# Retention chunk products (keys by values, scores by values) moved from fp32 operands to split F32R high and low operands

A Trainium2 kernel in raw Bass, reviewed for correctness before it was run.

## The reference

~~~python
import jax, jax.numpy as jnp
from jax import lax
import numpy as np
D_MODEL = 1024
BATCH = 1
SEQ = 1024
DEPTH = 2
DEC_BATCH = 1
DEC_SEQ = 64
PAST_LEN = 128
CHUNK = 64
D_CONV = D_MODEL
CONV_W = 3
RET_HEADS = 4
RET_DK = D_MODEL // 8
RET_DV = D_MODEL // 4
D_QK = RET_HEADS * RET_DK
D_RV = RET_HEADS * RET_DV
IN_SIZES = (D_CONV, D_CONV, D_CONV, D_CONV, D_QK, D_QK, D_RV, D_RV, D_MODEL, D_MODEL)
D_IN = sum(IN_SIZES)
ROPE_BASE = 10000.0
EPS = 1e-6
kernel_name = "gated_shortconv_retention_stream_step"
def rmsnorm(x, g):
    xf = x.astype(jnp.float32)
    y = xf * lax.rsqrt(jnp.mean(xf * xf, axis=-1, keepdims=True) + EPS)
    return (y * g.astype(jnp.float32)).astype(x.dtype)
def head_norm(o):
    return o * lax.rsqrt(jnp.mean(o * o, axis=-1, keepdims=True) + EPS)
def rotary(x, pos):
    half = RET_DK // 2
    inv = 1.0 / (ROPE_BASE ** (jnp.arange(half, dtype=jnp.float32) / half))
    ang = pos.astype(jnp.float32)[:, None] * inv[None, :]
    cos = jnp.cos(ang)[None, :, None, :]
    sin = jnp.sin(ang)[None, :, None, :]
    xf = x.astype(jnp.float32)
    x1, x2 = xf[..., :half], xf[..., half:]
    return jnp.concatenate([x1 * cos - x2 * sin, x1 * sin + x2 * cos], axis=-1)
def retention_chunk(q, k, v, s_prev, log_gamma):
    L = q.shape[2]
    idx = jnp.arange(L, dtype=jnp.float32)
    rel = idx[:, None] - idx[None, :]
    lg = log_gamma[:, None, None]
    decay = jnp.where(rel >= 0, jnp.exp(lg * jnp.maximum(rel, 0.0)), 0.0)
    scores = jnp.einsum('bhid,bhjd->bhij', q, k) * decay[None]
    o = jnp.einsum('bhij,bhjv->bhiv', scores, v)
    q_dec = jnp.exp(log_gamma[:, None] * (idx + 1.0))[None, :, :, None]
    o = o + jnp.einsum('bhid,bhdv->bhiv', q, s_prev) * q_dec
    k_dec = jnp.exp(log_gamma[:, None] * (L - 1.0 - idx))[None, :, :, None]
    s_new = (jnp.exp(log_gamma * L)[None, :, None, None] * s_prev
             + jnp.einsum('bhjd,bhjv->bhdv', k * k_dec, v))
    return o, s_new
def retention(q, k, v, s_prev, log_gamma):
    Bn, T = q.shape[0], q.shape[1]
    q, k, v = (a.transpose(0, 2, 1, 3) for a in (q, k, v))
    if T <= CHUNK:
        o, s = retention_chunk(q, k, v, s_prev, log_gamma)
    else:
        n = T // CHUNK
        def to_chunks(a):
            return a.reshape(Bn, RET_HEADS, n, CHUNK, a.shape[-1]).transpose(2, 0, 1, 3, 4)
        def body(s, qkv):
            qc, kc, vc = qkv
            oc, s_next = retention_chunk(qc, kc, vc, s, log_gamma)
            return s_next, oc
        s, oc = lax.scan(body, s_prev, (to_chunks(q), to_chunks(k), to_chunks(v)))
        o = oc.transpose(1, 2, 0, 3, 4).reshape(Bn, RET_HEADS, T, RET_DV)
    return o.transpose(0, 2, 1, 3), s
def mixer_layer(x, conv_buf, s_prev, pos, g, w_in, conv_w, w_a, w_r, w_o, log_gamma):
    Bn, T, _ = x.shape
    h = rmsnorm(x, g)
    p = h @ w_in
    split_at = np.cumsum(IN_SIZES)[:-1].tolist()
    hc, b, c, z_a, q, k, v, z_r, g_a, g_r = jnp.split(p, split_at, axis=-1)
    u = c * hc
    u_pad = jnp.concatenate([conv_buf.astype(u.dtype), u], axis=1)
    conv = (conv_w[0] * u_pad[:, 0:T] + conv_w[1] * u_pad[:, 1:T + 1]
            + conv_w[2] * u_pad[:, 2:T + 2])
    a = ((b * conv) * jax.nn.silu(z_a)) @ w_a
    new_buf = u_pad[:, -(CONV_W - 1):]
    qr = rotary(q.reshape(Bn, T, RET_HEADS, RET_DK), pos)
    kr = rotary(k.reshape(Bn, T, RET_HEADS, RET_DK), pos) * (RET_DK ** -0.5)
    vr = v.reshape(Bn, T, RET_HEADS, RET_DV).astype(jnp.float32)
    o, s_new = retention(qr, kr, vr, s_prev.astype(jnp.float32), log_gamma)
    o = head_norm(o).astype(x.dtype).reshape(Bn, T, D_RV)
    r = (o * jax.nn.silu(z_r)) @ w_r
    merged = jax.nn.sigmoid(g_a) * a + jax.nn.sigmoid(g_r) * r
    return x + merged @ w_o, new_buf, s_new
def setup_inputs(seed: int = 0) -> dict:
    key = jax.random.key(seed)
    ks = jax.random.split(key, 12)
    f32 = jnp.float32
    x_prompt = jax.random.normal(ks[0], (BATCH, SEQ, D_MODEL), f32)
    x_sample = jax.random.normal(ks[1], (DEC_BATCH, DEC_SEQ, D_MODEL), f32)
    state_conv = jax.random.normal(ks[2], (DEPTH, DEC_BATCH, CONV_W - 1, D_CONV), f32)
    state_ret = 0.5 * jax.random.normal(ks[3], (DEPTH, DEC_BATCH, RET_HEADS, RET_DK, RET_DV), f32)
    norm_g = 1.0 + 0.02 * jax.random.normal(ks[4], (DEPTH, D_MODEL), f32)
    w_in = jax.random.normal(ks[5], (DEPTH, D_MODEL, D_IN), f32) * D_MODEL ** -0.5
    conv_w = jax.random.normal(ks[6], (DEPTH, CONV_W, D_CONV), f32) * CONV_W ** -0.5
    w_a = jax.random.normal(ks[7], (DEPTH, D_CONV, D_MODEL), f32) * D_CONV ** -0.5
    w_r = jax.random.normal(ks[8], (DEPTH, D_RV, D_MODEL), f32) * D_RV ** -0.5
    w_o = jax.random.normal(ks[9], (DEPTH, D_MODEL, D_MODEL), f32) * D_MODEL ** -0.5
    final_g = 1.0 + 0.02 * jax.random.normal(ks[10], (D_MODEL,), f32)
    return {"x_prompt": x_prompt, "x_sample": x_sample, "state_conv": state_conv,
            "state_ret": state_ret, "norm_g": norm_g, "w_in": w_in, "conv_w": conv_w,
            "w_a": w_a, "w_r": w_r, "w_o": w_o, "final_g": final_g}
def reference(x_prompt, x_sample, state_conv, state_ret, norm_g, w_in, conv_w, w_a, w_r, w_o, final_g):
    log_gamma = jnp.log(1.0 - 2.0 ** (-5.0 - jnp.arange(RET_HEADS, dtype=jnp.float32)))
    Bp, Tp = x_prompt.shape[0], x_prompt.shape[1]
    Ts = x_sample.shape[1]
    pos_p = jnp.arange(Tp, dtype=jnp.int32)
    pos_s = PAST_LEN + jnp.arange(Ts, dtype=jnp.int32)
    buf_p0 = jnp.zeros((Bp, CONV_W - 1, D_CONV), x_prompt.dtype)
    s_p0 = jnp.zeros((Bp, RET_HEADS, RET_DK, RET_DV), jnp.float32)
    xp, xs = x_prompt, x_sample
    conv_p, ret_p, conv_s, ret_s = [], [], [], []
    for l in range(DEPTH):
        xp, bp, sp = mixer_layer(xp, buf_p0, s_p0, pos_p, norm_g[l], w_in[l], conv_w[l],
                                 w_a[l], w_r[l], w_o[l], log_gamma)
        xs, bs, ss = mixer_layer(xs, state_conv[l], state_ret[l], pos_s, norm_g[l], w_in[l],
                                 conv_w[l], w_a[l], w_r[l], w_o[l], log_gamma)
        conv_p.append(bp)
        ret_p.append(sp)
        conv_s.append(bs)
        ret_s.append(ss)
    y_prompt = rmsnorm(xp, final_g)
    y_sample = rmsnorm(xs, final_g)
    return (y_prompt, y_sample, jnp.stack(conv_p), jnp.stack(ret_p), jnp.stack(conv_s), jnp.stack(ret_s))
_drawn_inputs = setup_inputs
def setup_inputs(seed=0):
    import zlib
    import numpy as np
    out = dict(_drawn_inputs(seed))
    spreads = {}
    factors = {}
    for name, (base, spread) in spreads.items():
        noise = np.random.default_rng([zlib.crc32(name.encode()), seed]).standard_normal(out[name].shape)
        drawn = base * np.exp(spread * noise) if base else spread * noise
        out[name] = __import__('jax').numpy.asarray(drawn.astype(out[name].dtype))
    for name, factor in factors.items():
        out[name] = (out[name] * factor).astype(out[name].dtype)
    return out
~~~

## The kernel before

This version passed the check below.

Parts that the change does not touch are left out, as marked.

~~~python
import concourse.bass as bass
from concourse import mybir
from contextlib import ExitStack
F32 = mybir.dt.float32
F32R = mybir.dt.float32r
ALU = mybir.AluOpType
ACT = mybir.ActivationFunctionType
ds = bass.ds
P = 128
D = 1024
KT = D // P
SEQ, DEC, PAST = 1024, 64, 128
LAYERS = 2
HEADS, DK, DV = 4, 128, 256
CHUNK = 128
NCH = SEQ // CHUNK
SAMP = SEQ
TAIL = SAMP + DEC
COLS = TAIL + 4
U_SAMP = SEQ + 2
BANK = 512
THIRD = COLS // 3
LAST = TAIL - 2 * THIRD
EPS = 1e-6
OPEN = 1
Y_POOL = (2, 5)
Y_DVE = (0, 1, 3, 4, 6, 7, 8)
HC, B_, C_, ZA, Q_, K_, V_, ZR, GA, GR = 0, 1024, 2048, 3072, 4096, 4608, 5120, 6144, 7168, 8192
WL = 96
UL = 120
BL = 52
W_GR, W_A, W_AG, W_O = 32, 40, 72, 88
U_GR, U_A, U_AG, U_O = 56, 64, 96, 112
MASK, KDEC, KDECS, OA_, OB_, G128, G64 = 0, 128, 129, 130, 131, 132, 133
NHC = 134
PG, PW, PF, PS = 0, 16, 64, 72
NPAR = 104
def build(nc, x_prompt, x_sample, state_conv, state_ret, norm_g, w_in, conv_w, w_a, w_r, w_o, final_g,
          rope_c, head_c, ident_c, y_prompt, y_sample, conv_p, ret_p, conv_s, ret_s, x_keep):
    with ExitStack() as ctx:
        base = (nc.sbuf_base + 63) // 64 * 64
        size = 212 * 1024 - 5 * 1024
        at = [0]
        def place(name, shape, dtype, offset=None):
            n = 4
            for s in shape[1:]:
                n *= s
            if dtype == mybir.dt.bfloat16:
                n //= 2
            if offset is None:
                offset = at[0]
                at[0] += (n + 31) // 32 * 32
            return nc.alloc_sbuf_tensor_at(name, shape, dtype, offset=base + offset), (offset + n + 31) // 32 * 32
        TILE = COLS * 4
        act_hi, _ = place("act_hi", [P, KT, COLS], F32R)
        act_lo, _ = place("act_lo", [P, KT, COLS], F32R)
        y_rows, _ = place("y_rows", [P, NCH + 1, D], F32, offset=0)
        row_squares, _ = place("row_squares", [P, NCH + 1, D], mybir.dt.bfloat16, offset=0)
        r_at = at[0]
        r, _ = place("r", [P, KT, COLS], F32)
        x_rows, _ = place("x_rows", [P, NCH, D], F32, offset=r_at)
        area = at[0]
        at[0] += 2 * KT * TILE
        x, _ = place("x", [P, KT, COLS], F32, offset=area)
        prod_hi, e = place("prod_hi", [P, KT, COLS], F32R, offset=area)
        prod_lo, _ = place("prod_lo", [P, KT, COLS], F32R, offset=e)
        g_rows, _ = place("g_rows", [P, D], F32, offset=area + KT * TILE)
        o_hi, e = place("o_hi", [P, 2, COLS], F32R, offset=area)
        o_lo, e = place("o_lo", [P, 2, COLS], F32R, offset=e)
        S, e = place("S", [P, NCH + 2, DV], F32, offset=e)
        V, e = place("V", [P, NCH + 1, DV], F32, offset=e)
        K, e = place("K", [P, NCH + 1, DK], F32, offset=e)
        rstd_row, _ = place("rstd_row", [P, COLS], F32, offset=e)
        assert e >= area + KT * TILE
        Pr, e = place("Pr", [P, NCH + 1, CHUNK], F32, offset=e)
        kT, _ = place("kT", [P, COLS], F32, offset=e)
        zs, e = place("zs", [P, 2, COLS], F32, offset=e)
        rope, e = place("rope", [P, 2, COLS], F32, offset=e)
        qT, e = place("qT", [P, COLS], F32, offset=e)
        junk = []
        for c in range(4):
            t, e2 = place(f"junk{c}", [P, DV], mybir.dt.bfloat16, offset=e if c < 3 else None)
            junk.append(t)
            e = e2 if c < 3 else e
        assert e <= area + 2 * KT * TILE
        w_raw = [place(f"w_raw{s}", [P, D], F32)[0] for s in range(2)]
        w_hi = [place(f"w_hi{s}", [P, D], F32R)[0] for s in range(2)]
        w_lo = [place(f"w_lo{s}", [P, D], F32R)[0] for s in range(2)]
        T0, _ = place("T0", [P, COLS], F32)
        t1_at = at[0]
        U, _ = place("U", [P, COLS + 4], F32)
        par_rows, _ = place("par_rows", [P, P], F32, offset=t1_at + 64)
        T1 = U[:, 2:2 + COLS]
        ident, _ = place("ident", [P, P], F32)
        ones, _ = place("ones", [P, P], F32)
        par, _ = place("par", [P, NPAR], F32)
        hc, _ = place("hc", [P, NHC], F32)
        conv_keep, _ = place("conv_keep", [P, 2, 2, KT], F32)
        sums, _ = place("sums", [P, 9], F32)
# ... lines 100 to 105 left out
        I = ident[:, :]
        ps = ctx.enter_context(nc.psum_tensor("ps", [P, 8, BANK], F32))
# ... lines 108 to 120 left out
        def sem(name):
            return ctx.enter_context(nc.semaphore(name))
# ... lines 123 to 145 left out
        ssq_added = sem("ssq_added")
        norm_summed = sem("norm_summed")
        norm_part = sem("norm_part")
        mean_ready = sem("mean_ready")
        norm_power = sem("norm_power")
        diag_ready = sem("diag_ready")
        rstd_spread = sem("rstd_spread")
        rstd_copied = sem("rstd_copied")
        normed = sem("normed")
        xg_hi_ready = sem("xg_hi_ready")
        xg_ready = sem("xg_ready")
        xg_read = sem("xg_read")
        h_hi_ready = sem("h_hi_ready")
        h_ready = sem("h_ready")
        x_stored = [sem(f"x_stored{g}") for g in range(4)]
        x_loaded = [sem(f"x_loaded{g}") for g in range(4)]
        rope_loaded = sem("rope_loaded")
        head_loaded = sem("head_loaded")
        state_loaded = sem("state_loaded")
        states_stored = sem("states_stored")
        swapped = sem("swapped")
        swapped_sin = sem("swapped_sin")
        rotated = sem("rotated")
        roped = sem("roped")
        z_gate = sem("z_gate")
        scanned = sem("scanned")
        sample_state = sem("sample_state")
        o_squared = sem("o_squared")
        o_mean = sem("o_mean")
        o_power = sem("o_power")
        o_rstd = sem("o_rstd")
        sample_copied = sem("sample_copied")
        o_hi_ready = sem("o_hi_ready")
        o_split = sem("o_split")
        r_cleared = sem("r_cleared")
        r_gated = sem("r_gated")
        conv_kept = sem("conv_kept")
        conv_stored = sem("conv_stored")
        u_ready = sem("u_ready")
        conv_first = sem("conv_first")
        conv_second = sem("conv_second")
        conv_third = sem("conv_third")
        a_gate = sem("a_gate")
        a_product = sem("a_product")
        a_hi_ready = sem("a_hi_ready")
        a_split = sem("a_split")
        merged = sem("merged")
        m_hi_ready = sem("m_hi_ready")
        m_split = sem("m_split")
# ... lines 195 to 209 left out
        def _(sp):
# ... lines 211 to 214 left out
            sp.dma_start(T0[0:DEC, 0:D], x_sample[0]).then_inc(rows_loaded[NCH], 16)
            def load(n, s, src, shape_k, first=False):
                if not first:
                    sp.wait_ge(weights_split, n - 1)
# ... lines 219 to 354 left out
        def _(act):
# ... lines 356 to 362 left out
            for c in range(NCH + 1):
# ... lines 364 to 367 left out
                if c % 2 == 0 and c < NCH:
                    act.wait_ge(rows_turned, c + 1)
                    a, n = chunk_cols(c)
                    nc.scalar.activation(x[:, :, a:a + n], psf[:, 0:KT * n].rearrange("p (k n) -> p k n", k=KT),
                                         ACT.Copy).then_inc(x_cols_act, 1)
            act.wait_ge(x_cols_dve, 5)
            act.wait_ge(rows_squared, NCH + 1)
            act.wait_ge(params_turned, 1)
            nc.scalar.activation(par[:, :], ps[:, 6, 0:NPAR], ACT.Copy).then_inc(params_ready, 1)
            act.wait_ge(params_ready, 1)
            def square(l, m):
                act.wait_ge(ssq_added, l * KT + m + OPEN)
                nc.scalar.activation(T0[:, :], x[:, ds(m, 1), :].rearrange("p a n -> p (a n)"), ACT.Square).then_inc(squared, 1)
            def copy_rstd(k):
                act.wait_ge(rstd_spread, k * 2 + 1)
                nc.scalar.activation(rstd_row[:, 0:SEQ], small, ACT.Copy).then_inc(rstd_copied, 1)
                act.wait_ge(rstd_spread, k * 2 + 2)
                nc.scalar.activation(rstd_row[:, SEQ:COLS], ps[:, 6, 0:COLS - SEQ], ACT.Copy).then_inc(rstd_copied, 1)
            def output_high(b):
                act.wait_ge(small_read, b + 1 + OPEN)
                nc.scalar.activation(o_hi[:, :, SAMP:TAIL], T1s, ACT.Copy).then_inc(o_hi_ready, 1)
                for v in range(2):
                    act.wait_ge(small_read, b + v + 2 + OPEN)
                    nc.scalar.activation(o_hi[:, v, 0:SEQ], T1[:, 0:SEQ], ACT.Copy).then_inc(o_hi_ready, 1)
            def head(l, h):
                _, u2, bb = head_bases(l, h)
# ... lines 394 to 397 left out
                def unit(j):
                    act.wait_ge(unit_done, u2 * 2 + j + 1 + OPEN)
                def batch(b):
                    act.wait_ge(small_done, b + 1)
                def swap(j, scale):
                    unit(j)
                    turn = T1 if first and j else T0[:, :]
                    if not (first and j):
                        act.wait_ge(roped, n * 2 + j + OPEN)
                    nc.scalar.activation(cols(turn[0:64, :]), slot(j)[64:128], ACT.Copy, scale=scale).then_inc(swapped, 1)
                act.wait_ge(small_read, bb + OPEN)
                act.dma_start(hc[:, :], head_c[ds(h, 1)].rearrange("a p n -> (a p) n")).then_inc(head_loaded, 16)
                if first:
                    copy_rstd(l)
                    swap(0, DK ** -0.5)
                    for m in range(KT):
                        act.wait_ge(normed, l * KT + m + 1)
                        if m < KT - 1:
                            act.wait_ge(xg_read, l * (KT - 1) + m + 1)
                        else:
                            unit(1)
                        nc.scalar.activation(act_hi[:, m, :], x[:, m, :], ACT.Copy).then_inc(h_hi_ready, 1)
                    act.wait_ge(h_ready, l * KT + KT)
                act.wait_ge(states_stored, n * 32 + OPEN)
                act.dma_start(S[:, NCH + 1, :], state_ret[ds(l, 1), 0, ds(h, 1)].rearrange("a b p n -> (a b p) n")).then_inc(state_loaded, 16)
                if not first:
                    output_high(bb)
                    swap(0, DK ** -0.5)
                swap(1, 1.0)
                batch(b0 + B_KT)
                act.wait_ge(head_loaded, n * 16 + 16)
                nc.scalar.activation(K[:, 0:NCH, :], small_k, ACT.Identity, scale=hc[:, KDEC:KDEC + 1]).then_inc(small_read, 1)
                for v, t in enumerate((T0[:, :], T1)):
                    unit(uv + v)
                    if v == 0:
                        act.wait_ge(roped, n * 2 + 2 + OPEN)
                    else:
                        act.wait_ge(o_split, n * 3 + OPEN)
                    nc.scalar.activation(cols(t), slot(v), ACT.Copy).then_inc(slot_read[v], 1)
                    batch(b0 + B_V0 + v)
                    nc.scalar.activation(V[:, 0:NCH, v * P:(v + 1) * P], small_k, ACT.Copy).then_inc(small_read, 1)
                batch(b0 + B_X)
                nc.scalar.activation(K[0:DEC, NCH, :], k_s, ACT.Identity, scale=hc[0:DEC, KDECS:KDECS + 1])
                nc.scalar.activation(V[0:DEC, NCH, :], v_s, ACT.Copy).then_inc(sample_copied, 1)
                unit(uv + 2)
                nc.scalar.activation(cols(zs[:, 0, :]), slot(0), ACT.Sigmoid).then_inc(z_gate, 1)
                batch(b0 + B_S)
                nc.scalar.activation(junk[0][0:DEC, :], small_v[0:DEC, 2, :], ACT.Square, accum_out=sums[0:DEC, 8:9]).then_inc(o_squared, 1)
                for g in range(2):
                    batch(b0 + B_OA + g)
                    for c in range(4):
                        i = nc.scalar.activation(junk[c][:, :], small_v[:, c, :], ACT.Square, accum_out=sums[:, 4 * g + c:4 * g + c + 1])
                    i.then_inc(o_squared, 1)
                    if g == 0:
                        unit(uv + 3)
                        nc.scalar.activation(cols(zs[:, 1, :]), slot(1), ACT.Sigmoid).then_inc(z_gate, 1)
                act.wait_ge(sample_state, n + 1)
                act.dma_start(ret_p[ds(l, 1), 0, ds(h, 1)].rearrange("a b p n -> (a b p) n"), S[:, NCH - 1, :]).then_inc(states_stored, 16)
                act.dma_start(ret_s[ds(l, 1), 0, ds(h, 1)].rearrange("a b p n -> (a b p) n"), S[:, NCH, :]).then_inc(states_stored, 16)
            with act.Fori(0, LAYERS) as l:
                act.wait_ge(unit_done, l * UL + OPEN)
                for m in range(KT):
                    act.wait_ge(slot_read[m % 2], l * (UL // 2) + OPEN)
                    nc.scalar.activation(act_hi[:, m, :], x[:, m, :], ACT.Copy,
                                         scale=par[:, ds(l * KT + m + PG, 1)]).then_inc(xg_hi_ready, 1)
                head(l, 0)
                with act.Fori(1, HEADS) as h:
                    head(l, h)
                output_high(l * BL + BL - 3)
                for j in range(2):
                    act.wait_ge(unit_done, l * UL + U_GR - 8 + j + 1 + OPEN)
                    act.wait_ge(o_split, (l * HEADS + HEADS) * 3 + OPEN)
                    nc.scalar.activation(cols((T0[:, :], T1)[j]), slot(j), ACT.Sigmoid).then_inc(slot_read[j], 1)
                with act.Fori(1, KT // 2) as i:
                    for j in range(2):
                        act.wait_ge(unit_done, l * UL + U_GR + i * 2 + j + 1 + OPEN)
                        act.wait_ge(r_gated, l * KT + i * 2 + j + OPEN)
                        nc.scalar.activation(cols((T0[:, :], T1)[j]), slot(j), ACT.Sigmoid).then_inc(slot_read[j], 1)
                act.wait_ge(r_gated, l * KT + KT + OPEN)
                act.wait_ge(states_stored, (l + 1) * (32 * HEADS) + OPEN)
                with act.Fori(0, KT) as m:
# ... lines 479 to 481 left out
                    act.wait_ge(a_split, t + OPEN)
                    nc.scalar.activation(cols(T0[:, :]), slot(0), ACT.Copy).then_inc(slot_read[0], 1)
                    act.wait_ge(u_ready, t + 1)
                    own = par[:, ds(l * 24 + m + (PW + 16), 1)]
                    nc.scalar.activation(T0[:, 0:SEQ], T1[:, 0:SEQ], ACT.Identity, scale=own)
                    nc.scalar.activation(T0[:, SAMP:TAIL], T1[:, U_SAMP:U_SAMP + DEC], ACT.Identity, scale=own).then_inc(conv_first, 1)
                    act.wait_ge(unit_done, u2 * 2 + 4 + OPEN)
                    act.wait_ge(conv_third, t + 1)
                    nc.scalar.activation(cols(T1), slot(1), ACT.Sigmoid).then_inc(a_gate, 1)
                    act.wait_ge(a_product, t + 1)
                    nc.scalar.activation(prod_hi[:, ds(m, 1), :].rearrange("p a n -> p (a n)"), T0[:, :], ACT.Copy).then_inc(a_hi_ready, 1)
                act.wait_ge(a_split, l * KT + KT + OPEN)
                def gate_a(l, m):
# ... lines 495 to 500 left out
                for m in range(KT):
                    act.wait_ge(merged, l * KT + m + 1 + OPEN)
                    nc.scalar.activation(act_hi[:, m, :], r[:, m, :], ACT.Copy).then_inc(m_hi_ready, 1)
                with act.Fori(0, KT // 2 - 1) as i:
                    for j in range(2):
# ... lines 506 to 510 left out
            for c in Y_POOL:
                act.wait_ge(y_turned, c + 1)
                a = 2 * BANK * (c % 3)
                nc.scalar.activation(y_rows[:, c, :], psf[:, a:a + D], ACT.Copy, scale=power[:, c:c + 1]).then_inc(y_scaled, 1)
        @block.vector
        def _(dve):
            V_ = nc.vector
# ... lines 518 to 550 left out
            def gated_output(hn, b):
                dve.wait_ge(small_done, b + 1)
                V_.tensor_tensor(T1s, o_s, zs[:, :, SAMP:TAIL], ALU.mult).then_inc(small_read, 1)
                dve.wait_ge(o_hi_ready, hn * 3 + 1)
                V_.tensor_tensor(o_lo[:, :, SAMP:TAIL], T1s, o_hi[:, :, SAMP:TAIL].bitcast(F32), ALU.subtract).then_inc(o_split, 1)
                for v in range(2):
                    dve.wait_ge(small_done, b + v + 2)
                    dve.wait_ge(o_split, hn * 3 + v + 1 + OPEN)
                    V_.tensor_tensor(T1[:, 0:SEQ], small, zs[:, v, 0:SEQ], ALU.mult).then_inc(small_read, 1)
                    dve.wait_ge(o_hi_ready, hn * 3 + v + 2)
                    V_.tensor_tensor(o_lo[:, v, 0:SEQ], T1[:, 0:SEQ], o_hi[:, v, 0:SEQ].bitcast(F32), ALU.subtract).then_inc(o_split, 1)
            def head(l, h):
                _, u2, bb = head_bases(l, h)
# ... lines 564 to 567 left out
                def unit(j):
                    dve.wait_ge(unit_done, u2 * 2 + j + 1 + OPEN)
                def batch(b):
                    dve.wait_ge(small_done, b + 1)
                def add_r(w):
                    unit(2 + w)
                    V_.tensor_tensor(cols(r[:, w, :]), slot(w % 2), cols(r[:, w, :]), ALU.add).then_inc(slot_read[w % 2], 1)
                def turn(j):
                    return T1 if first and j else T0[:, :]
                def rotate(j, out, scale, meanwhile=None):
                    rotate_slot(j, out, scale)
                    rotate_rest(j, out, meanwhile)
                def rotate_slot(j, out, scale):
                    unit(j)
                    if not (first and j):
                        dve.wait_ge(roped, n * 2 + j + OPEN)
                    V_.tensor_scalar(cols(turn(j)[64:128, :]), slot(j)[0:64], scale, None, ALU.mult)
                    dve.wait_ge(swapped, n * 2 + j + 1)
                    V_.scalar_tensor_tensor(cols(out[:, :]), slot(j), scale, cols(rope[:, 0, :]), ALU.mult, ALU.mult).then_inc(slot_read[j], 1)
                def rotate_rest(j, out, meanwhile=None):
                    dve.wait_ge(slot_read[j], u2 + 1 + OPEN)
                    V_.tensor_tensor(turn(j), turn(j), rope[:, 1, :], ALU.mult).then_inc(swapped_sin, 1)
# ... lines 590 to 592 left out
                    if first:
                        V_.tensor_tensor(out[:, :], out[:, :], turn(j), ALU.add).then_inc(rotated, 1)
                        dve.wait_ge(rotated, l * 2 + j + 1)
                        V_.tensor_tensor(out[:, :], out[:, :], rstd_row[:, :], ALU.mult).then_inc(roped, 1)
                    else:
                        V_.tensor_tensor(out[:, :], out[:, :], turn(j), ALU.add).then_inc(roped, 1)
                def normal_tile(m):
                    dve.wait_ge(x_stored[m // 2], l * 16 + 16)
                    V_.scalar_tensor_tensor(x[:, m, :], x[:, m, :], par[:, ds(l * KT + m + PG, 1)], rstd_row[:, :],
                                            ALU.mult, ALU.mult).then_inc(normed, 1)
                def scan(c, last):
                    if c == 0:
                        i = V_.tensor_copy(S[:, 0, :], small_v[:, 0, :])
                    else:
                        i = V_.scalar_tensor_tensor(S[:, c, :], S[:, c - 1, :], hc[:, G128:G128 + 1], small_v[:, c % 4, :], ALU.mult, ALU.add)
                    i.then_inc(small_read if last else scanned, 1)
                def normalise(k, rows, c0, nch, src):
                    dve.wait_ge(o_squared, n * 3 + k + 1)
                    V_.tensor_scalar(means[0:rows, c0:c0 + nch], sums[0:rows, c0:c0 + nch], hc[0:rows, OA_:OA_ + 1], EPS, ALU.mult, ALU.add).then_inc(o_mean, 1)
                    dve.wait_ge(o_power, n * 3 + k + 1)
                    V_.tensor_scalar(rstds[0:rows, c0:c0 + nch], power[0:rows, c0:c0 + nch], hc[0:rows, OB_:OB_ + 1], None, ALU.mult).then_inc(o_rstd, 1)
                    dve.wait_ge(o_rstd, n * 3 + k + 1)
                    V_.tensor_tensor(V[0:rows, c0:c0 + nch, :], src, rstds[0:rows, c0:c0 + nch, None].to_broadcast([rows, nch, DV]), ALU.mult).then_inc(small_read, 1)
                dve.wait_ge(rope_loaded, l * 16 + 16)
                if not first:
                    dve.wait_ge(slot_read[1], u2 + OPEN)
                    gated_output(n - 1, bb)
                if first:
                    dve.wait_ge(rstd_copied, l * 2 + 2)
                    for m in range(5):
                        normal_tile(m)
                    rotate_slot(0, kT, DK ** -0.5)
                    for m in range(KT):
                        if 1 <= m < 4:
                            normal_tile(4 + m)
                        dve.wait_ge(h_hi_ready, l * KT + m + 1)
                        V_.tensor_tensor(act_lo[:, m, :], x[:, m, :], act_hi[:, m, :].bitcast(F32), ALU.subtract).then_inc(h_ready, 1)
                    rotate_slot(1, qT, 1.0)
                    rotate_rest(0, kT)
                    rotate_rest(1, qT)
                else:
                    rotate(0, kT, DK ** -0.5)
                    rotate(1, qT, 1.0, lambda: add_r(0))
                if first:
                    dve.wait_ge(r_cleared, l * 3 + 3)
                else:
                    for w in range(1, KT):
                        add_r(w)
                batch(b0 + B_SC)
                dve.wait_ge(head_loaded, n * 16 + 16)
                V_.tensor_tensor(Pr[:, 0:NCH, :], small_k, hc[:, None, MASK:MASK + CHUNK].to_broadcast([P, NCH, CHUNK]), ALU.mult).then_inc(small_read, 1)
                batch(b0 + B_X)
                dve.wait_ge(sample_copied, n + 1)
                V_.tensor_tensor(Pr[0:DEC, NCH, 0:DEC], score_s, hc[0:DEC, MASK:MASK + DEC], ALU.mult).then_inc(small_read, 1)
                def silu(v):
                    unit(uv + 2 + v)
                    dve.wait_ge(z_gate, n * 2 + v + 1)
                    V_.tensor_tensor(cols(zs[:, v, :]), slot(v), cols(zs[:, v, :]), ALU.mult).then_inc(slot_read[v], 1)
                batch(b0 + B_KVA)
                for c in range(4):
                    if c:
                        dve.wait_ge(scanned, n * 6 + c)
                    scan(c, c == 3)
                batch(b0 + B_KVB)
                dve.wait_ge(small_read, b0 + B_KVA + 1 + OPEN)
                for c in range(4, 8):
                    if c > 4:
                        dve.wait_ge(scanned, n * 6 + c - 1)
                    scan(c, c == 7)
                batch(b0 + B_S)
                dve.wait_ge(state_loaded, n * 16 + 16)
                V_.scalar_tensor_tensor(S[:, NCH, :], S[:, NCH + 1, :], hc[:, G64:G64 + 1], small_v[:, 0, :], ALU.mult, ALU.add).then_inc(sample_state, 1)
                normalise(0, DEC, 8, 1, small_v[0:DEC, 2:3, :])
                silu(0)
                batch(b0 + B_OA)
# ... lines 668 to 677 left out
            with dve.Fori(0, LAYERS) as l:
                for m in range(KT):
# ... lines 680 to 682 left out
                    V_.scalar_tensor_tensor(act_lo[:, m, :], x[:, m, :], par[:, ds(l * KT + m + PG, 1)],
                                            act_hi[:, m, :].bitcast(F32), ALU.mult, ALU.subtract).then_inc(xg_ready, 1)
                head(l, 0)
                with dve.Fori(1, HEADS) as h:
# ... lines 687 to 692 left out
                for j in range(2):
                    dve.wait_ge(slot_read[j], l * (UL // 2) + (U_GR - 8) // 2 + 5 + OPEN)
                    V_.tensor_tensor(r[:, j, :], r[:, j, :], (T0[:, :], T1)[j], ALU.mult).then_inc(r_gated, 1)
                with dve.Fori(1, KT // 2) as i:
                    for j in range(2):
                        dve.wait_ge(slot_read[j], l * (UL // 2) + U_GR // 2 + i + 1 + OPEN)
                        rm = r[:, ds(i * 2 + j, 1), :].rearrange("p a n -> p (a n)")
                        V_.tensor_tensor(rm, rm, (T0[:, :], T1)[j], ALU.mult).then_inc(r_gated, 1)
                with dve.Fori(0, KT) as m:
                    t = l * KT + m
# ... lines 703 to 707 left out
                    V_.tensor_tensor(T1[:, 2 * THIRD:SEQ], ps[:, 5, 0:SEQ - 2 * THIRD], T0[:, 2 * THIRD:SEQ], ALU.mult)
                    V_.tensor_tensor(T1[:, U_SAMP:U_SAMP + DEC], ps[:, 5, SEQ - 2 * THIRD:LAST], T0[:, SAMP:TAIL], ALU.mult).then_inc(slot_read[1], 1)
                    dve.wait_ge(slot_read[1], u2 + 1 + OPEN)
                    dve.wait_ge(conv_stored, l * 64 + OPEN)
                    V_.tensor_copy(conv_keep[:, 0, :, ds(m, 1)].rearrange("p r a -> p (r a)"), T1[:, SEQ - 2:SEQ])
                    V_.tensor_copy(conv_keep[:, 1, :, ds(m, 1)].rearrange("p r a -> p (r a)"), T1[:, U_SAMP + DEC - 2:U_SAMP + DEC]).then_inc(conv_kept, 1)
                    V_.tensor_copy(T1[:, SEQ:SEQ + 1], par[:, ds(l * 16 + m + PS, 1)])
                    V_.tensor_copy(T1[:, SEQ + 1:SEQ + 2], par[:, ds(l * 16 + m + (PS + 8), 1)]).then_inc(u_ready, 1)
                    dve.wait_ge(conv_first, t + 1)
                    tap(l * 24 + m + (PW + 8), 1).then_inc(conv_second, 1)
# ... lines 718 to 725 left out
                    dve.wait_ge(slot_read[1], u2 + 2 + OPEN)
                    V_.tensor_tensor(T0[:, :], T0[:, :], T1, ALU.mult).then_inc(a_product, 1)
                    dve.wait_ge(a_hi_ready, t + 1)
                    V_.tensor_tensor(prod_lo[:, ds(m, 1), :].rearrange("p a n -> p (a n)"), T0[:, :],
                                     prod_hi[:, ds(m, 1), :].rearrange("p a n -> p (a n)").bitcast(F32), ALU.subtract).then_inc(a_split, 1)
                def merge(l, m, rm):
                    u2 = l * (UL // 2) + U_AG // 2 + m
# ... lines 733 to 769 left out
        def _(pe):
# ... lines 771 to 800 left out
            def norm_spread_sample(l):
                pe.wait_ge(rstd_copied, l * 2 + 1)
                mm(ps[:, 6, 0:COLS - SEQ], ones[0:DEC, :], T0[0:DEC, SAMP:COLS], start=True, stop=True).then_inc(rstd_spread, 1)
            def tile_products(s, ws, hi, lo, k, ktiles, a):
                terms = ((w_hi[ws], hi), (w_hi[ws], lo), (w_lo[ws], hi))
# ... lines 806 to 810 left out
                return done
            def unit(n, u2, s, hi=act_hi, lo=act_lo, between={}, ready=None, read=None):
                pe.wait_ge(weights_split, n + 1)
                pe.wait_ge(slot_read[s], u2 + OPEN)
# ... lines 815 to 825 left out
            def w_r_unit(n0, u2, w, o_ready):
                if w % 4 == 0:
                    pe.wait_ge(weights_split, n0 + w // 4 + 1)
                if w == 0:
                    pe.wait_ge(o_split, o_ready + OPEN)
                pe.wait_ge(slot_read[w % 2], u2 + w // 2 + OPEN)
                for k in range(2):
# ... lines 833 to 836 left out
            def turn_output_sample(b):
                pe.wait_ge(small_read, b + OPEN)
                for v in range(2):
                    i = mm(o_s[:, v, :], V[0:DEC, NCH, v * P:(v + 1) * P], I[0:DEC, 0:DEC], start=True, stop=True)
                i.then_inc(small_done, 1)
            def turn_output(v, b):
                pe.wait_ge(small_read, b + OPEN)
                for c in range(NCH):
                    i = nc.tensor.transpose(small_k[:, c, :], V[:, c, v * P:(v + 1) * P], I)
# ... lines 846 to 849 left out
            def head(l, h):
# ... lines 851 to 855 left out
                def turn_keys():
                    pe.wait_ge(small_read, b0 + B_KT + OPEN)
                    pe.wait_ge(roped, n * 2 + 1 + OPEN)
                    for c in range(NCH):
                        i = nc.tensor.transpose(small_k[:, c, :], kT[:, c * CHUNK:(c + 1) * CHUNK], I)
                    i.then_inc(small_done, 1)
                def scores():
                    pe.wait_ge(small_read, b0 + B_SC + OPEN)
                    pe.wait_ge(roped, n * 2 + 2 + OPEN)
                    for c in range(NCH):
                        a = c * CHUNK
                        i = mm(small_k[:, c, :], kT[:, a:a + CHUNK], qT[:, a:a + CHUNK], start=True, stop=True)
                    i.then_inc(small_done, 1)
                def turn_values(v):
                    pe.wait_ge(small_read, b0 + B_V0 + v + OPEN)
                    pe.wait_ge(slot_read[v], u1 + 1 + OPEN)
                    for c in range(NCH):
                        i = nc.tensor.transpose(small_k[:, c, :], (T0[:, :], T1)[v][:, c * CHUNK:(c + 1) * CHUNK], I)
                    i.then_inc(small_done, 1)
                def sample_batch():
                    pe.wait_ge(small_read, b0 + B_X + OPEN)
                    mm(score_s, kT[:, SAMP:TAIL], qT[:, SAMP:TAIL], start=True, stop=True)
                    nc.tensor.transpose(k_s, kT[:, SAMP:TAIL], I)
                    for v, src in enumerate((T0[:, :], T1)):
                        i = nc.tensor.transpose(v_s[:, v * P:(v + 1) * P], src[:, SAMP:TAIL], I)
                    i.then_inc(small_done, 1)
                def keys_by_values(g):
                    pe.wait_ge(small_read, b0 + B_KVA + g + OPEN)
                    for c in range(4):
                        i = mm(small_v[:, c, :], K[:, 4 * g + c, :], V[:, 4 * g + c, :], start=True, stop=True)
                    i.then_inc(small_done, 1)
                def sample_output():
                    pe.wait_ge(small_read, b0 + B_S + OPEN)
                    pe.wait_ge(state_loaded, n * 16 + 16)
                    mm(small_v[:, 0, :], K[0:DEC, NCH, :], V[0:DEC, NCH, :], start=True, stop=True)
                    mm(small_v[0:DEC, 2, :], Pr[0:DEC, NCH, 0:DEC], V[0:DEC, NCH, :], start=True, stop=False)
                    mm(small_v[0:DEC, 2, :], qT[:, SAMP:TAIL], S[:, NCH + 1, :], start=False, stop=True).then_inc(small_done, 1)
                def outputs(g):
                    pe.wait_ge(small_read, b0 + B_OA + g + OPEN)
                    for c in range(4 * g, 4 * g + 4):
                        i = mm(small_v[:, c % 4, :], Pr[:, c, :], V[:, c, :], start=True, stop=c == 0)
                        if c:
                            i = mm(small_v[:, c % 4, :], qT[:, c * CHUNK:(c + 1) * CHUNK], S[:, c - 1, :], start=False, stop=True)
                    i.then_inc(small_done, 1)
                if first:
                    unit(n0, u2, 0, ready=lambda k: pe.wait_ge(xg_ready, l * KT + k + 1),
                         between={2: lambda: norm_spread(l), 5: lambda: norm_spread_sample(l)})
                    unit(n0 + 1, u2, 1, read=xg_read)
                else:
                    unit(n0, u2, 0, between=output_batches(bb))
                    unit(n0 + 1, u2, 1)
                    for w in range(KT):
                        w_r_unit(n0 + 2, u2 + 1, w, n * 3)
                if first:
                    unit(n1, u1, 0, ready=lambda k: pe.wait_ge(h_ready, l * KT + k + 1))
                    unit(n1 + 1, u1, 1, between={2: turn_keys, 5: scores, 7: lambda: turn_values(0)})
                else:
                    unit(n1, u1, 0, between={2: turn_keys, 6: scores})
                    unit(n1 + 1, u1, 1, between={3: lambda: turn_values(0)})
                unit(n1 + 2, u1 + 1, 0, between={2: lambda: turn_values(1), 4: sample_batch, 6: lambda: keys_by_values(0)})
                unit(n1 + 3, u1 + 1, 1, between={0: lambda: keys_by_values(1), 2: sample_output, 4: lambda: outputs(0)})
                outputs(1)
            with pe.Fori(0, LAYERS) as l:
                head(l, 0)
                with pe.Fori(1, HEADS) as h:
# ... lines 921 to 936 left out
                for j in range(2):
                    unit(l * WL + W_O + j, l * (UL // 2) + U_O // 2, j,
                         ready=(lambda k: pe.wait_ge(m_split, l * KT + k + 1)) if j == 0 else None)
                with pe.Fori(1, KT // 2) as i:
                    for j in range(2):
# ... lines 942 to 953 left out
_INS = ["x_prompt", "x_sample", "state_conv", "state_ret", "norm_g", "w_in", "conv_w", "w_a", "w_r", "w_o", "final_g"]
_OUTS = [(1, SEQ, D), (1, DEC, D), (LAYERS, 1, 2, D), (LAYERS, 1, HEADS, DK, DV),
# ... lines 956 to 979 left out
def kernel(**inputs):
# ... lines 981 to 986 left out
    for name in _INS:
        a = _np.ascontiguousarray(inputs[name])
        arrays[f"in_{name}_dram"] = a
        args.append(nc.dram_tensor(f"in_{name}_dram", a.shape, _mybir.dt.from_np(a.dtype), kind="ExternalInput").ap())
    for name, a in shape_constants(_np).items():
        arrays[name] = a
        args.append(nc.dram_tensor(name, a.shape, _mybir.dt.from_np(a.dtype), kind="ExternalInput").ap())
    for i, shape in enumerate(_OUTS):
        args.append(nc.dram_tensor(f"out_{i}_dram", shape, _mybir.dt.float32, kind="ExternalOutput").ap())
    args.append(nc.dram_tensor("x_keep", (P, KT, COLS), _mybir.dt.float32, kind="Internal").ap())
# ... lines 997 to 1000 left out
~~~

## The change

The change replaces the fp32 keys-by-values and scores-by-values matmuls of the prompt's retention chunks with three F32R matmuls each over high and low parts, as the projections already do. ScalarE writes the rounded high parts `K_hi`, `V_hi` and `Pr_hi` where `K`, `V` and `Pr` stood. VectorE subtracts to form `K_lo`, `V_lo` and `Pr_lo`, which share space with `o_hi` and `o_lo` while those are idle. The decayed scores pass through `T1`, so that both engines can read them after the PSUM batch is released.

~~~diff
--- before.py
+++ after.py
@@ -66,13 +66,20 @@
         prod_lo, _ = place("prod_lo", [P, KT, COLS], F32R, offset=e)
         g_rows, _ = place("g_rows", [P, D], F32, offset=area + KT * TILE)
         o_hi, e = place("o_hi", [P, 2, COLS], F32R, offset=area)
         o_lo, e = place("o_lo", [P, 2, COLS], F32R, offset=e)
+        K_lo, e2 = place("K_lo", [P, NCH, DK], F32R, offset=area)
+        V_lo, e2 = place("V_lo", [P, NCH, DV], F32R, offset=e2)
+        Pr_lo, e2 = place("Pr_lo", [P, NCH, CHUNK], F32R, offset=e2)
+        assert e2 <= e
         S, e = place("S", [P, NCH + 2, DV], F32, offset=e)
+        V_hi, _ = place("V_hi", [P, NCH, DV], F32R, offset=e)
         V, e = place("V", [P, NCH + 1, DV], F32, offset=e)
+        K_hi, _ = place("K_hi", [P, NCH, DK], F32R, offset=e)
         K, e = place("K", [P, NCH + 1, DK], F32, offset=e)
         rstd_row, _ = place("rstd_row", [P, COLS], F32, offset=e)
         assert e >= area + KT * TILE
+        Pr_hi, _ = place("Pr_hi", [P, NCH, CHUNK], F32R, offset=e)
         Pr, e = place("Pr", [P, NCH + 1, CHUNK], F32, offset=e)
         kT, _ = place("kT", [P, COLS], F32, offset=e)
         zs, e = place("zs", [P, 2, COLS], F32, offset=e)
         rope, e = place("rope", [P, 2, COLS], F32, offset=e)
@@ -166,8 +173,12 @@
         swapped = sem("swapped")
         swapped_sin = sem("swapped_sin")
         rotated = sem("rotated")
         roped = sem("roped")
+        k_hi_ready = sem("k_hi_ready")
+        v_hi_ready = sem("v_hi_ready")
+        pr_hi_ready = sem("pr_hi_ready")
+        pr_split = sem("pr_split")
         z_gate = sem("z_gate")
         scanned = sem("scanned")
         sample_state = sem("sample_state")
         o_squared = sem("o_squared")
@@ -425,18 +436,25 @@
                     swap(0, DK ** -0.5)
                 swap(1, 1.0)
                 batch(b0 + B_KT)
                 act.wait_ge(head_loaded, n * 16 + 16)
-                nc.scalar.activation(K[:, 0:NCH, :], small_k, ACT.Identity, scale=hc[:, KDEC:KDEC + 1]).then_inc(small_read, 1)
+                nc.scalar.activation(K_hi[:, :, :], small_k, ACT.Identity, scale=hc[:, KDEC:KDEC + 1]).then_inc(k_hi_ready, 1)
+                def scores_high():
+                    act.wait_ge(small_read, b0 + B_SC + 1 + OPEN)
+                    nc.scalar.activation(Pr_hi[:, :, :], T1[:, 0:SEQ].rearrange("p (c n) -> p c n", c=NCH), ACT.Copy).then_inc(pr_hi_ready, 1)
+                if not first:
+                    scores_high()
                 for v, t in enumerate((T0[:, :], T1)):
                     unit(uv + v)
                     if v == 0:
                         act.wait_ge(roped, n * 2 + 2 + OPEN)
                     else:
-                        act.wait_ge(o_split, n * 3 + OPEN)
+                        act.wait_ge(pr_split, n + 1)
                     nc.scalar.activation(cols(t), slot(v), ACT.Copy).then_inc(slot_read[v], 1)
+                    if first and v == 0:
+                        scores_high()
                     batch(b0 + B_V0 + v)
-                    nc.scalar.activation(V[:, 0:NCH, v * P:(v + 1) * P], small_k, ACT.Copy).then_inc(small_read, 1)
+                    nc.scalar.activation(V_hi[:, :, v * P:(v + 1) * P], small_k, ACT.Copy).then_inc(v_hi_ready, 1)
                 batch(b0 + B_X)
                 nc.scalar.activation(K[0:DEC, NCH, :], k_s, ACT.Identity, scale=hc[0:DEC, KDECS:KDECS + 1])
                 nc.scalar.activation(V[0:DEC, NCH, :], v_s, ACT.Copy).then_inc(sample_copied, 1)
                 unit(uv + 2)
@@ -637,11 +655,24 @@
                     dve.wait_ge(r_cleared, l * 3 + 3)
                 else:
                     for w in range(1, KT):
                         add_r(w)
+                batch(b0 + B_KT)
+                dve.wait_ge(head_loaded, n * 16 + 16)
+                dve.wait_ge(k_hi_ready, n + 1)
+                V_.scalar_tensor_tensor(K_lo[:, :, :], small_k, hc[:, KDEC:KDEC + 1], K_hi[:, :, :].bitcast(F32),
+                                        ALU.mult, ALU.subtract).then_inc(small_read, 1)
                 batch(b0 + B_SC)
-                dve.wait_ge(head_loaded, n * 16 + 16)
-                V_.tensor_tensor(Pr[:, 0:NCH, :], small_k, hc[:, None, MASK:MASK + CHUNK].to_broadcast([P, NCH, CHUNK]), ALU.mult).then_inc(small_read, 1)
+                dve.wait_ge(o_split, n * 3 + OPEN)
+                dve.wait_ge(roped, n * 2 + 2 + OPEN)
+                decayed = T1[:, 0:SEQ].rearrange("p (c n) -> p c n", c=NCH)
+                V_.tensor_tensor(decayed, small_k, hc[:, None, MASK:MASK + CHUNK].to_broadcast([P, NCH, CHUNK]), ALU.mult).then_inc(small_read, 1)
+                dve.wait_ge(pr_hi_ready, n + 1)
+                V_.tensor_tensor(Pr_lo[:, :, :], decayed, Pr_hi[:, :, :].bitcast(F32), ALU.subtract).then_inc(pr_split, 1)
+                for v in range(2):
+                    batch(b0 + B_V0 + v)
+                    dve.wait_ge(v_hi_ready, n * 2 + v + 1)
+                    V_.tensor_tensor(V_lo[:, :, v * P:(v + 1) * P], small_k, V_hi[:, :, v * P:(v + 1) * P].bitcast(F32), ALU.subtract).then_inc(small_read, 1)
                 batch(b0 + B_X)
                 dve.wait_ge(sample_copied, n + 1)
                 V_.tensor_tensor(Pr[0:DEC, NCH, 0:DEC], score_s, hc[0:DEC, MASK:MASK + DEC], ALU.mult).then_inc(small_read, 1)
                 def silu(v):
@@ -878,12 +909,16 @@
                     nc.tensor.transpose(k_s, kT[:, SAMP:TAIL], I)
                     for v, src in enumerate((T0[:, :], T1)):
                         i = nc.tensor.transpose(v_s[:, v * P:(v + 1) * P], src[:, SAMP:TAIL], I)
                     i.then_inc(small_done, 1)
+                def split_product(out, a_hi, a_lo, c, last):
+                    mm(out, a_hi[:, c, :], V_hi[:, c, :], start=True, stop=False)
+                    mm(out, a_hi[:, c, :], V_lo[:, c, :], start=False, stop=False)
+                    return mm(out, a_lo[:, c, :], V_hi[:, c, :], start=False, stop=last)
                 def keys_by_values(g):
                     pe.wait_ge(small_read, b0 + B_KVA + g + OPEN)
                     for c in range(4):
-                        i = mm(small_v[:, c, :], K[:, 4 * g + c, :], V[:, 4 * g + c, :], start=True, stop=True)
+                        i = split_product(small_v[:, c, :], K_hi, K_lo, 4 * g + c, True)
                     i.then_inc(small_done, 1)
                 def sample_output():
                     pe.wait_ge(small_read, b0 + B_S + OPEN)
                     pe.wait_ge(state_loaded, n * 16 + 16)
@@ -892,9 +927,9 @@
                     mm(small_v[0:DEC, 2, :], qT[:, SAMP:TAIL], S[:, NCH + 1, :], start=False, stop=True).then_inc(small_done, 1)
                 def outputs(g):
                     pe.wait_ge(small_read, b0 + B_OA + g + OPEN)
                     for c in range(4 * g, 4 * g + 4):
-                        i = mm(small_v[:, c % 4, :], Pr[:, c, :], V[:, c, :], start=True, stop=c == 0)
+                        i = split_product(small_v[:, c % 4, :], Pr_hi, Pr_lo, c, c == 0)
                         if c:
                             i = mm(small_v[:, c % 4, :], qT[:, c * CHUNK:(c + 1) * CHUNK], S[:, c - 1, :], start=False, stop=True)
                     i.then_inc(small_done, 1)
                 if first:
~~~

## The check

The check is the build for the chip, then a run in the instruction-level simulator with its race detector on. The run must end, and the outputs must be finite and agree with the reference within bounds. The ways it can end:

A. it passes
B. a data race: two accesses to the same memory (SBUF, PSUM or DRAM) that nothing orders, a PSUM bank conflict among them
C. a semaphore race: a wait that different increments can meet, or an increment or clear that is not ordered with a wait and can change what the wait sees
D. deadlock or hang: instructions wait on each other for ever, whether the build finds the cycle, the simulator stops, or the run times out
E. NaN or inf turns up in an output or on the way
F. wrong values: finite, but they differ from the reference by more than the check allows
G. a read of memory that was never written or still holds another tile's data, or an access out of bounds
H. the build refuses the kernel: no space, an operand or instruction that the hardware rules do not allow, or a check of the builder such as low-precision accumulation
I. the chip stops the program with an error

## The review, before the run

**Space.** `o_hi` and `o_lo` take 2 × 8736 = 17472 bytes. `K_lo`, `V_lo` and `Pr_lo` take 4096 + 8192 + 4096 = 16384, so `assert e2 <= e` holds. `V_hi`, `K_hi` and `Pr_hi` cover chunks 0–7 of `V`, `K` and `Pr`. The sample's chunk `NCH` lies beyond them and stays fp32. `at[0]` does not grow.

**Low parts over `o_hi`/`o_lo`.**
- In heads 1–3, PE reads `o_hi` and `o_lo` in `w_r_unit`. VectorE writes `K_lo` only after `add_r(7)`, which waits for `unit_done` at `u2*2+10+OPEN`, the eighth such unit.
- ScalarE's earlier `o_hi` writes are closed by the `o_hi_ready` waits in `gated_output`.
- In the other direction, the next `o_hi`/`o_lo` write follows `small_done` of `turn_output_sample`. PE issues that after `outputs(1)`, the last reader of the low parts.
- At layer end, `prod_hi` waits for `r_gated`, which comes later still.

**Low parts over `x` in the first head.** This overlap is new, because head 0 did not write any other tensor over `x` tiles 0–3 before. The x stores are awaited in `normal_tile` (`x_stored[m // 2]`). ScalarE's reads are closed by `h_hi_ready` for each `m`. VectorE's own reads finish before its later waits on its own `slot_read` and `rotated`.

**`T1`.** This is the place that deserves the least trust.
- `decayed` overwrites `T1` after `o_split >= n*3+OPEN` (previous gated output) and `roped >= n*2+2+OPEN` (first head's `turn(1)`).
- ScalarE reads it after `small_read >= b0+B_SC+1+OPEN`; VectorE reads it again after `pr_hi_ready`.
- ScalarE's value copy into `T1` waits for `pr_split >= n+1`, which covers both readers and, through VectorE, the old `o_split` wait.

**`Pr_hi` over `rstd_row`.** The writer is now ScalarE. It waits on a `small_read` that VectorE raises after waiting for `roped`, so the last `rstd_row` multiply is done.

**PSUM small banks.** ScalarE reads `small_k`, raises `k_hi_ready` or `v_hi_ready`, then VectorE reads and raises `small_read`, then PE writes again. The two engines never overlap on a bank.

**Counts.** Each head still raises `small_read` once per batch: ten batches, plus three for the output, giving BL = 52 per layer. `k_hi_ready`, `pr_hi_ready` and `pr_split` rise once per head against `n + 1`. `v_hi_ready` rises twice against `n*2+v+1`. The next increment of each is behind the wait for the current one.

**Deadlock, first head.** PE finishes `n1`, then runs `turn_keys`. ScalarE forms `K_hi`; VectorE forms `K_lo`, which releases `scores`. ScalarE copies value half 0 before `scores_high`, and it needs only the finished `n1` and `roped`. `turn_values(0)` then has both its semaphores.

**Deadlock, later heads.** `scores` sits inside unit `n1`, so ScalarE may run `scores_high` before waiting for that unit. `pr_split` needs only `Pr_hi`, which ScalarE has already issued. VectorE needs all eight `add_r` first, and their units precede `n1` on PE. No cycle appears.

**Matmul operands and groups.** PE sees the high parts through VectorE's `small_read`, raised after each high-part semaphore. `Pr_lo` precedes the `V_lo` operations in VectorE order. Two 256-column groups share a bank and each `start=True` clears the bank's bits (the Trainium skill, "PSUM — Partial Sum Buffer"). Each group ends before the next starts, so this is harmless. The fp32 `qT`·`S` product still accumulates with `start=False` into the same fp32 region.

**`V` reuse.** `normalise` overwrites `V_hi` chunks 0–3 after `outputs(0)` completes, while `outputs(1)` reads chunks 4–7.

**Build rules.** `bitcast(F32)` on strided F32R slices, F32R outputs from ScalarE and VectorE, and `scalar_tensor_tensor` with one PSUM input all occur in the old code. The four new semaphores look affordable.

**Numerics.** hi·hi + hi·lo + lo·hi drops only lo·lo, the form the projections appear to use. `K_lo` uses the same `hc` scale as `K_hi`. Every element of each split tensor is written before it is read.

Chances: A 87%, B 5%, C 1%, D 2%, E 0.5%, F 2%, G 0.5%, H 1.5%, I 0.5%.

Forecast: A

## The result

The version passed the check.

## Which parts matter

Each of these was run through the same check:

- the change without its part at lines 435 to 643 (from `act.wait_ge(o_split, n * 3 + OPEN)`) of the kernel before: deadlocked ("DeadlockException: Deadlock detected! / simulate(): machine quiescent with 8 timeline(s) still parked — deadlock: /   core 0 I-1131: parked on SemWait { wait: SyncWait { sync_type: semaphore, id: 129, ant_name: Some("small_done"), wait_mode: sem_ge_reg, wait_value: None, wait_reg: Some("Activation_tmp_1128") }, receive_overhead_ns: 8 }")

## Why

The version passed. Each new buffer has a chain of semaphores from its writers to its readers.

**The `small_read` handover.** ScalarE used to raise `small_read` after `K`. It now raises `k_hi_ready`. VectorE waits `dve.wait_ge(k_hi_ready, n + 1)`, forms `K_lo`, and raises `small_read` once for the batch. `V_hi` and `V_lo` follow the same pattern with `v_hi_ready`. PE therefore still sees one increment per batch, and only after both engines have read the bank.

The run without the change's part at lines 435 to 643 supports this. The changed `K_hi` line sits above that range, so it kept raising `k_hi_ready`, while VectorE's `K_lo` step was gone.

- In code order, ScalarE's `batch(b0 + B_V0 + v)` waits for a `small_done` that PE raises in `turn_values`.
- PE's `scores` comes before `turn_values` and waits `pe.wait_ge(small_read, b0 + B_SC + OPEN)`.
- That count lacks the increment for the key batch, so PE waits first and ScalarE waits behind it.

The message shows ScalarE ("Activation_tmp_1128") parked on `small_done`. That fits this chain, but it does not name the source line.

**`T1` as scratch.** Three accesses follow one another.

- VectorE writes `decayed` after `o_split` and `roped`.
- ScalarE reads it in `scores_high` after `small_read` reaches `b0 + B_SC + 1 + OPEN`.
- VectorE reads it again after `pr_hi_ready`. That wait also closes VectorE's read of its own earlier write, because `pr_hi_ready` depends on the increment attached to that write.

ScalarE's next write to `T1` waits `act.wait_ge(pr_split, n + 1)`. With only the old `o_split` wait there, nothing would hold that copy behind the `Pr_lo` subtraction: `small_read` is raised before the subtraction, and `turn_values(0)` needs no more than that. That would be a race on `T1`; not run alone.

**Order inside VectorE.** `Pr_lo` comes before the `V_lo` loop. If it came after, VectorE would wait at `batch(b0 + B_V0 + 1)` for `turn_values(1)`. PE would wait there for `slot_read[1]`, and ScalarE would wait for `pr_split` before raising it. That is a cycle; not run.

**Shared space.**

- The low parts take 16384 bytes of the 17472 of `o_hi` and `o_lo`.
- In later heads, `K_lo` follows all eight `add_r` calls, whose units contain PE's last reads of `o_hi` and `o_lo`.
- In the first head, the space is `x` tiles 0 to 3. The DMA and ScalarE reads of these tiles in the code shown are closed by `x_stored` in `normal_tile` and by the `h_hi_ready` waits. VectorE's own subtractions from them raise `h_ready`, which ScalarE waits for before it forms `K_hi`, and `K_lo` waits for `k_hi_ready`.
- `Pr_hi` overlies `rstd_row`. ScalarE's write follows a `small_read` raised after VectorE's wait on `roped`, so the last `rstd_row` multiply is done.

**Products.** PE waits for `small_read` through the sample batch. By then VectorE has waited for each high part and formed each low part. `Pr_lo` is covered by more than queue order: `turn_values(1)` needs the `T1` copy, which waits for `pr_split`.

In `split_product` only the first matmul has `start=True`, and `stop` changes only on the last. The one dropped term is low times low.

**Not settled.** The run left out a wide range, so it does not test `pr_split`, the `roped` wait or the other new waits one by one. Several definitions, such as the batch constants, are among the lines left out. No error margin is printed.

## On a chip

The pass says nothing direct about how closely the simulator's F32R rounding and three-term products match the chip's; nothing shown settles that. The Trainium skill's "PSUM — Partial Sum Buffer" says two engines on one bank and quadrant at once raise an error and give wrong data, even when both only read. The code orders the ScalarE and VectorE reads of the key and value batches by `k_hi_ready` and `v_hi_ready`, but no chip run is shown.

## The review in hindsight

The forecast was right. The deciding step was to follow `small_read` after its increment moved from ScalarE to VectorE. The review put it as "ScalarE reads `small_k`, raises `k_hi_ready` or `v_hi_ready`, then VectorE reads and raises `small_read`, then PE writes again". It then counted one increment per batch. The run with a part left out stopped in a way that fits a missing increment there.

Its treatment of `T1` was also sound. It tied `pr_split` to both readers of `decayed` and saw that the wait replaces the old `o_split` wait through VectorE.

It left two useful points unsaid. VectorE's second read of `T1` is ordered behind its own write only through ScalarE's `pr_hi_ready`. And `Pr_lo` must come before the second pass of the `V_lo` loop, since the `T1` copy, and so `turn_values(1)`, depends on it. The review noted that order only as a reason why PE sees `Pr_lo`. Neither gap changes the forecast.

## What to carry to other kernels

When a second engine starts to read a PSUM batch, move the bank's release to the last reader, put a separate semaphore between the two readers, and recount one release per batch. In the run that lost part of such a handover, the simulator reported a deadlock, with one engine parked on the batch semaphore. When a scratch buffer gains a second reader, check that the next writer's waits cover both readers; here one wait on `pr_split` does, because the second reader itself waits for the first. The Trainium skill's "VectorE: DVE Perf Modes" says program order does not make a same-engine read after write safe, so check that some wait between the two depends on the write.
